# Placement of the Pool engine's low-half split of a projection weight chunk within the first layer's opening norm

A Trainium2 kernel in raw Bass, reviewed for correctness before it was run.

## The reference

~~~python
import math
import jax, jax.numpy as jnp
from jax import lax
import numpy as np
D_MODEL = 1024
BATCH = 1
SEQ = 256
DEPTH = 2
DEC_BATCH = 1
DEC_SEQ = 512
PAST_LEN = 128
GRID_W = 64
HEAD_DIM = 64
AXIAL_DIM = HEAD_DIM // 2
GQA_HEADS = 8
GQA_KV_HEADS = 2
GQA_GROUP = GQA_HEADS // GQA_KV_HEADS
DIFF_HEADS = 4
DIFF_V_DIM = 2 * HEAD_DIM
GQA_Q = GQA_HEADS * HEAD_DIM
GQA_KV = GQA_KV_HEADS * HEAD_DIM
DIFF_QK = DIFF_HEADS * 2 * HEAD_DIM
DIFF_V = DIFF_HEADS * DIFF_V_DIM
MIX_WIDTH = GQA_Q + DIFF_V
IN_WIDTH = GQA_Q + 2 * GQA_KV + 2 * DIFF_QK + DIFF_V
SPLITS = (GQA_Q, GQA_Q + GQA_KV, GQA_Q + 2 * GQA_KV, GQA_Q + 2 * GQA_KV + DIFF_QK, GQA_Q + 2 * GQA_KV + 2 * DIFF_QK)
D_FF = ((8 * D_MODEL + 3 * 256 - 1) // (3 * 256)) * 256
ROPE_THETA = 10000.0
Q_BLOCK = 128
NORM_EPS = 1e-6
DIFF_NORM_EPS = 1e-5
kernel_name = "hybrid_gqa_axial_diffattn_encoder"
def rms_norm(x, g, eps):
    xf = x.astype(jnp.float32)
    y = xf * lax.rsqrt(jnp.mean(xf * xf, axis=-1, keepdims=True) + eps)
    return (y * g.astype(jnp.float32)).astype(x.dtype)
def rope_angles(pos, dim):
    inv = ROPE_THETA ** (-jnp.arange(0, dim, 2, dtype=jnp.float32) / dim)
    ang = pos.astype(jnp.float32)[:, None] * inv[None, :]
    return jnp.cos(ang), jnp.sin(ang)
def apply_rope(x, cos, sin):
    half = x.shape[-1] // 2
    shp = (1, x.shape[1]) + (1,) * (x.ndim - 3) + (half,)
    c = cos.reshape(shp).astype(x.dtype)
    s = sin.reshape(shp).astype(x.dtype)
    x1, x2 = x[..., :half], x[..., half:]
    return jnp.concatenate([x1 * c - x2 * s, x1 * s + x2 * c], axis=-1)
def to_blocks(a):
    B, S = a.shape[:2]
    return jnp.moveaxis(a.reshape((B, S // Q_BLOCK, Q_BLOCK) + a.shape[2:]), 1, 0)
def from_blocks(o):
    o = jnp.moveaxis(o, 0, 1)
    return o.reshape((o.shape[0], o.shape[1] * o.shape[2]) + o.shape[3:])
def gqa_attention(q, k, v):
    scale = HEAD_DIM ** -0.5
    def block(qb):
        s = jnp.einsum('bqkgd,bskd->bkgqs', qb, k).astype(jnp.float32) * scale
        p = jax.nn.softmax(s, axis=-1).astype(v.dtype)
        return jnp.einsum('bkgqs,bskd->bqkgd', p, v)
    return from_blocks(lax.map(block, to_blocks(q)))
def diff_attention(q1, q2, k1, k2, v, lam):
    scale = HEAD_DIM ** -0.5
    def block(qs):
        q1b, q2b = qs
        s1 = jnp.einsum('bqhd,bshd->bhqs', q1b, k1).astype(jnp.float32) * scale
        s2 = jnp.einsum('bqhd,bshd->bhqs', q2b, k2).astype(jnp.float32) * scale
        p = (jax.nn.softmax(s1, axis=-1) - lam * jax.nn.softmax(s2, axis=-1)).astype(v.dtype)
        return jnp.einsum('bhqs,bshe->bqhe', p, v)
    return from_blocks(lax.map(block, (to_blocks(q1), to_blocks(q2))))
def encoder_layer(x, layer_idx, axial_cs, seq_cs, w_in, w_out, attn_norm, gqa_q_norm, gqa_k_norm,
                  lq1, lk1, lq2, lk2, diff_sub_norm, ffn_norm, w_gate_up, w_down):
    B, S, _ = x.shape
    (row_c, row_s, col_c, col_s) = axial_cs
    (t_c, t_s) = seq_cs
    h = rms_norm(x, attn_norm, NORM_EPS)
    proj = h @ w_in
    q_g, k_g, v_g, q_d, k_d, v_d = jnp.split(proj, SPLITS, axis=-1)
    q_g = rms_norm(q_g.reshape(B, S, GQA_HEADS, HEAD_DIM), gqa_q_norm, NORM_EPS)
    k_g = rms_norm(k_g.reshape(B, S, GQA_KV_HEADS, HEAD_DIM), gqa_k_norm, NORM_EPS)
    v_g = v_g.reshape(B, S, GQA_KV_HEADS, HEAD_DIM)
    def axial(a):
        return jnp.concatenate([apply_rope(a[..., :AXIAL_DIM], row_c, row_s),
                                apply_rope(a[..., AXIAL_DIM:], col_c, col_s)], axis=-1)
    q_g = axial(q_g).reshape(B, S, GQA_KV_HEADS, GQA_GROUP, HEAD_DIM)
    k_g = axial(k_g)
    o_g = gqa_attention(q_g, k_g, v_g).reshape(B, S, GQA_Q)
    q_d = apply_rope(q_d.reshape(B, S, DIFF_HEADS, 2, HEAD_DIM), t_c, t_s)
    k_d = apply_rope(k_d.reshape(B, S, DIFF_HEADS, 2, HEAD_DIM), t_c, t_s)
    v_d = v_d.reshape(B, S, DIFF_HEADS, DIFF_V_DIM)
    lambda_init = 0.8 - 0.6 * math.exp(-0.3 * layer_idx)
    lam = (jnp.exp(jnp.sum(lq1.astype(jnp.float32) * lk1.astype(jnp.float32)))
           - jnp.exp(jnp.sum(lq2.astype(jnp.float32) * lk2.astype(jnp.float32))) + lambda_init)
    o_d = diff_attention(q_d[..., 0, :], q_d[..., 1, :], k_d[..., 0, :], k_d[..., 1, :], v_d, lam)
    o_d = (rms_norm(o_d, diff_sub_norm, DIFF_NORM_EPS) * (1.0 - lambda_init)).reshape(B, S, DIFF_V)
    x = x + jnp.concatenate([o_g, o_d], axis=-1) @ w_out
    h = rms_norm(x, ffn_norm, NORM_EPS)
    gate, up = jnp.split(h @ w_gate_up, 2, axis=-1)
    return x + (jax.nn.silu(gate) * up) @ w_down
def encoder_trunk(x, w_in, w_out, attn_norm, gqa_q_norm, gqa_k_norm, diff_lambda_q1, diff_lambda_k1,
                  diff_lambda_q2, diff_lambda_k2, diff_sub_norm, ffn_norm, w_gate_up, w_down, final_norm):
    S = x.shape[1]
    rows = S // GRID_W
    row = jnp.repeat(jnp.arange(rows, dtype=jnp.int32), GRID_W)
    col = jnp.tile(jnp.arange(GRID_W, dtype=jnp.int32), rows)
    t = jnp.arange(S, dtype=jnp.int32)
    row_c, row_s = rope_angles(row, AXIAL_DIM)
    col_c, col_s = rope_angles(col, AXIAL_DIM)
    t_c, t_s = rope_angles(t, HEAD_DIM)
    for l in range(DEPTH):
        x = encoder_layer(x, l, (row_c, row_s, col_c, col_s), (t_c, t_s), w_in[l], w_out[l], attn_norm[l],
                          gqa_q_norm[l], gqa_k_norm[l], diff_lambda_q1[l], diff_lambda_k1[l],
                          diff_lambda_q2[l], diff_lambda_k2[l], diff_sub_norm[l], ffn_norm[l],
                          w_gate_up[l], w_down[l])
    return rms_norm(x, final_norm, NORM_EPS)
def setup_inputs(seed: int = 0) -> dict:
    key = jax.random.key(seed)
    ks = jax.random.split(key, 18)
    f32 = jnp.float32
    def gain(k, shape):
        return 1.0 + 0.02 * jax.random.normal(k, shape, f32)
    return {
        "x_prompt": jax.random.normal(ks[0], (BATCH, SEQ, D_MODEL), f32),
        "x_sample": jax.random.normal(ks[1], (DEC_BATCH, DEC_SEQ, D_MODEL), f32),
        "w_in": jax.random.normal(ks[2], (DEPTH, D_MODEL, IN_WIDTH), f32) * D_MODEL ** -0.5,
        "w_out": jax.random.normal(ks[3], (DEPTH, MIX_WIDTH, D_MODEL), f32) * MIX_WIDTH ** -0.5,
        "attn_norm": gain(ks[4], (DEPTH, D_MODEL)),
        "gqa_q_norm": gain(ks[5], (DEPTH, HEAD_DIM)),
        "gqa_k_norm": gain(ks[6], (DEPTH, HEAD_DIM)),
        "diff_lambda_q1": 0.1 * jax.random.normal(ks[7], (DEPTH, HEAD_DIM), f32),
        "diff_lambda_k1": 0.1 * jax.random.normal(ks[8], (DEPTH, HEAD_DIM), f32),
        "diff_lambda_q2": 0.1 * jax.random.normal(ks[9], (DEPTH, HEAD_DIM), f32),
        "diff_lambda_k2": 0.1 * jax.random.normal(ks[10], (DEPTH, HEAD_DIM), f32),
        "diff_sub_norm": gain(ks[11], (DEPTH, DIFF_V_DIM)),
        "ffn_norm": gain(ks[12], (DEPTH, D_MODEL)),
        "w_gate_up": jax.random.normal(ks[13], (DEPTH, D_MODEL, 2 * D_FF), f32) * D_MODEL ** -0.5,
        "w_down": jax.random.normal(ks[14], (DEPTH, D_FF, D_MODEL), f32) * D_FF ** -0.5,
        "final_norm": gain(ks[15], (D_MODEL,)),
    }
def reference(x_prompt, x_sample, w_in, w_out, attn_norm, gqa_q_norm, gqa_k_norm, diff_lambda_q1,
              diff_lambda_k1, diff_lambda_q2, diff_lambda_k2, diff_sub_norm, ffn_norm, w_gate_up, w_down,
              final_norm):
    y_prompt = encoder_trunk(x_prompt, w_in, w_out, attn_norm, gqa_q_norm, gqa_k_norm, diff_lambda_q1,
                             diff_lambda_k1, diff_lambda_q2, diff_lambda_k2, diff_sub_norm, ffn_norm,
                             w_gate_up, w_down, final_norm)
    y_sample = encoder_trunk(x_sample, w_in, w_out, attn_norm, gqa_q_norm, gqa_k_norm, diff_lambda_q1,
                             diff_lambda_k1, diff_lambda_q2, diff_lambda_k2, diff_sub_norm, ffn_norm,
                             w_gate_up, w_down, final_norm)
    return (y_prompt, y_sample)
_drawn_inputs = setup_inputs
def setup_inputs(seed=0):
    import zlib
    import numpy as np
    out = dict(_drawn_inputs(seed))
    spreads = {}
    factors = {'gqa_q_norm': 8.0,
     'gqa_k_norm': 8.0,
     'diff_lambda_q2': 4.136,
     'diff_sub_norm': 3.656,
     'ffn_norm': 3.2,
     'final_norm': 2.842}
    for name, (base, spread) in spreads.items():
        noise = np.random.default_rng([zlib.crc32(name.encode()), seed]).standard_normal(out[name].shape)
        drawn = base * np.exp(spread * noise) if base else spread * noise
        out[name] = __import__('jax').numpy.asarray(drawn.astype(out[name].dtype))
    for name, factor in factors.items():
        out[name] = (out[name] * factor).astype(out[name].dtype)
    return out
~~~

## The kernel before

This version passed the check below.

Parts that the change does not touch are left out, as marked.

~~~python
import concourse.bass as bass
from concourse import mybir
from contextlib import ExitStack
F32 = mybir.dt.float32
F32R = mybir.dt.float32r
BF16 = mybir.dt.bfloat16
F16 = mybir.dt.float16
ALU = mybir.AluOpType
ACT = mybir.ActivationFunctionType
AX = mybir.AxisListType
P = 128
D = 1024
KT = D // P
T_PROMPT, T_SAMPLE = 2, 4
T = T_PROMPT + T_SAMPLE
TOK = T * P
HALF_TOK = TOK // 2
L = 2
HD = 64
DIFF_V = 512
FF = 2816
FT = FF // P
EPS, SUB_EPS = 1e-6, 1e-5
PAIRS = 8
COLS = 512
PROJ = [(512, 256, 4, 2), (0, 512, 2, 8), (768, 512, 2, 8), (1280, 512, 2, 8), (1792, 512, 2, 0)]
G_KV, G_Q, G_DQ, G_DK, G_DV = range(5)
FIRST_BLOCK = [8, 0, 4, 10]
N_BLOCKS = [2, 4, 4, 4]
CHUNKS_IN = sum(KT // k for _, _, k, _ in PROJ)
CHUNKS_OUT = 2 * KT // 2
CHUNKS = CHUNKS_IN + CHUNKS_OUT
SPLIT_CHUNKS = CHUNKS_IN + 6
OUT_R = 4
ORDER = [0, 1, 3, 4, 2, 5]
POS = {_t: _i for _i, _t in enumerate(ORDER)}
OUT_UNITS = [(0, 0), (1, 0), (0, 1), (1, 1), (3, 0), (3, 1), (4, 0), (4, 1), (2, 0), (2, 1), (5, 1), (5, 0)]
ROW_DONE = {_t: max(_u for _u, _v in enumerate(OUT_UNITS) if _v[0] == _t) for _t in range(6)}
STEPS = PAIRS * 6
GROUPED = PAIRS // 2 * 6
RAW = 2
SPLIT = 2
assert CHUNKS % RAW == 0
GROUPS = [2, 4, 4, 4, 4, 4]
FIRST = [sum(GROUPS[:_g]) for _g in range(len(GROUPS))]
LAST_G = len(GROUPS) - 1
assert sum(GROUPS) == FT
GROUP = 4
RING = 8
RING_SLOT = [4, 5, 6, 7, 0, 1, 2, 3]
BANK_X, BANK_Y, BANK_Z = (0, 3), (1, 4), (2, 5)
DOWN_BANK = [6, 7, 2, 5, 3, 4]
LAST_BANK = [0, 1, 2, 5, 3, 4]
# ... lines 54 to 78 left out
OPERANDS = OUT_R + 7 * FT + 2 * FT
# ... lines 80 to 95 left out
LOADS = [[] for _ in range(4)]
# ... lines 97 to 103 left out
SOURCE = {}
# ... lines 105 to 119 left out
USED_AT = []
# ... lines 121 to 123 left out
LAST_USED = [(0, 3), (1, 1)]
A11, A12, S1, S2, S3, A22, S4 = range(7)
BLOCKS = [(A11, 0), (A12, 0), (A11, 1), (A12, 1), (S1, 0), (A22, 0), (S2, 0), (S3, 0), (S4, 0), (A22, 1), (S1, 1),
          (S2, 1), (A11, 2), (A12, 2), (S3, 1), (S4, 1), (S1, 2), (A22, 2), (S2, 2), (S3, 2), (S4, 2)]
EVENT = {_b: _e for _e, _b in enumerate(BLOCKS)}
OUT_BANKS = 5
BLOCK_BANK = [5 + _e % 3 if _e < 15 else 6 + _e % 2 for _e in range(len(BLOCKS))]
BLOCK_BEFORE = [max([_i for _i in range(_e) if BLOCK_BANK[_i] == BLOCK_BANK[_e]], default=None) for _e in range(len(BLOCKS))]
# ... lines 132 to 136 left out
BLOCK_AT = {b: max(e for e, (bb, _) in enumerate(BLOCKS) if bb == b) for b in range(7)}
P_SCALE = 2.0 ** 14
MAP_SCALE = 2.0 ** 6
def seq_of(t):
    return (0, T_PROMPT * P, t) if t < T_PROMPT else (T_PROMPT * P, T_SAMPLE * P, t - T_PROMPT)
def build(nc, x_prompt, x_sample, w_in, w_out, gqa_q_norm, gqa_k_norm, lam_vectors, sub_gains, gains, w_gate_up,
          w_down, ident_c, rope_c, laminit_c, y_prompt, y_sample):
    ctx = ExitStack()
    with ctx:
        def sb(name, shape, dt=F32, where=ctx):
            return where.enter_context(nc.sbuf_tensor(name, shape, dt))
        class Signal:
            def __init__(self, name, per, credit=0):
                self.sem = ctx.enter_context(nc.semaphore(name))
# ... lines 151 to 257 left out
        bank = ctx.enter_context(nc.psum_tensor("bank", [P, 8, 512], F32))
        BANK_T = 6
        BANK_PT, BANK_O, BANK_M = 4, 6, 7
        BANK_FILL = 7
# ... lines 262 to 283 left out
        hT_hi_done = Signal("hT_hi_done", 2 * T)
        hT_lo_done = Signal("hT_lo_done", 2 * T)
        s12_done = Signal("s12_done", 6)
        s34_done = Signal("s34_done", 6)
        block_tr = Signal("block_tr", len(BLOCKS))
        block_hi = Signal("block_hi", len(BLOCKS))
        block_lo = Signal("block_lo", len(BLOCKS))
        layer_consts = Signal("layer_consts", 1)
        proj_done = Signal("proj_done", 5 * T)
        headsq_done = Signal("headsq_done", 2 * T)
        hss_done = Signal("hss_done", 2 * T)
        hms_done = Signal("hms_done", 2 * T)
        hrstd_done = Signal("hrstd_done", 2 * T)
        scaled = Signal("scaled", 2 * T)
        copied = Signal("copied", 2 * T)
        rope_t_done = Signal("rope_t_done", 4 * T)
        rot_ready = Signal("rot_ready", 4 * T)
        rot_tr = Signal("rot_tr", 4 * T)
        qkT_done = Signal("qkT_done", 4 * T)
        v0_done = Signal("v0_done", 2 * T)
        v_rest = Signal("v_rest", 2 * T)
        v1_done = Signal("v1_done", 2 * T)
        v2_done = Signal("v2_done", 2 * T)
        qk_hi_done = Signal("qk_hi_done", 4 * PAIRS)
        qk_split = Signal("qk_split", 4 * PAIRS)
        scores_done = Signal("scores_done", 2 * PAIRS * T)
        max_done = Signal("max_done", PAIRS * T)
        exp_done = Signal("exp_done", 2 * PAIRS * T)
        inv_done = Signal("inv_done", PAIRS * T)
        ratio_done = Signal("ratio_done", 4 * T)
        p_comb = Signal("p_comb", 4 * T)
        pT_tr = [Signal("pT_tr0", PAIRS * T), Signal("pT_tr1", 4 * T)]
        pT_hi = [Signal("pT_hi0", PAIRS * T), Signal("pT_hi1", 4 * T)]
        pT_lo = [Signal("pT_lo0", PAIRS * T), Signal("pT_lo1", 4 * T)]
        o_done = Signal("o_done", PAIRS * T)
        oss_done = Signal("oss_done", 4 * T)
        oms_done = Signal("oms_done", 4 * T)
        orstd_done = Signal("orstd_done", 4 * T)
        mix_gqa = Signal("mix_gqa", 4 * T, credit=2)
        o_taken = Signal("o_taken", 4 * T, credit=1)
        mix_diff = Signal("mix_diff", 4 * T)
        mix_tr = Signal("mix_tr", 2 * PAIRS)
        mixT_hi_done = Signal("mixT_hi_done", 2 * PAIRS)
        mixT_lo_done = Signal("mixT_lo_done", 2 * PAIRS, credit=1)
        fill_done = Signal("fill_done", 2 * T)
        out_done = Signal("out_done", 2 * T)
        late_used = Signal("late_used", 3)
        ff_loaded = [Signal(f"ff_loaded{s}", len(LOADS[s])) for s in range(4)]
        t_done = Signal("t_done", 4 * FT)
        ff_hi = Signal("ff_hi", OPERANDS)
        ff_lo = Signal("ff_lo", OPERANDS)
        ff_used = Signal("ff_used", USED_AT[-1])
        last_done = Signal("last_done", 2 * T)
        last_used = Signal("last_used", len(LAST_USED))
        p1_kept = Signal("p1_kept", FT)
        c11_done = Signal("c11_done", FT)
        u2_kept = Signal("u2_kept", FT)
        u3_kept = Signal("u3_kept", FT)
        c22_done = Signal("c22_done", FT)
        c12_done = Signal("c12_done", FT)
        silu1_done = Signal("silu1_done", FT)
        silu2_done = Signal("silu2_done", FT)
        act_ready = Signal("act_ready", FT)
        actT_hi_done = Signal("actT_hi_done", FT)
        actT_lo_done = Signal("actT_lo_done", FT)
        y_stored = [Signal(f"y_stored{s}", 0) for s in range(3)]
        USED = {}
        for g, (_, _, k, _) in enumerate(PROJ):
            for kk in range(0, KT, k):
                USED[len(USED)] = (proj_done, g * T + T - 1) if kk == KT - k else (w_used, None)
        for c in range(2):
            USED[len(USED)] = (w_used, None)
            USED[len(USED)] = (fill_done, c * T + T - 1)
        count = 0
        for n in USED:
            if USED[n][1] is None:
                USED[n] = (w_used, count)
                count += 1
        assert count == w_used.per
        block = ctx.enter_context(nc.Block())
        def spread(ap, axis, n):
            shape = list(ap.shape)
            return ap.unsqueeze(axis).broadcast_to(shape[:axis] + [n] + shape[axis:])
        def loaded(l, s, what):
            return (l * len(LOADS[s]) + (LOADS[s].index(what) + 1)) * 16
        def down_added(g, c, t):
            return (4 + 2 * g + c) * T + down_order(c).index(t)
        def out_added(u):
            return 2 * T + u
        def last_added(u):
            return (4 + 2 * LAST_G) * T + u
        def one(ap):
            return ap.rearrange("p o c -> p (o c)")
        def at(i, n=1):
            return bass.ds(i, n)
        PARTS = (slice(0, T_PROMPT * P), slice(T_PROMPT * P, TOK))
        win = w_in.rearrange("l (k p) c -> l p k c", p=P)
        wout = w_out.rearrange("l (k p) c -> l p k c", p=P)
        wgu = w_gate_up.rearrange("l (k p) c -> l p k c", p=P)
        wdn = w_down.rearrange("l (k p) c -> l p k c", p=P)
        def load_x(engine, t):
            src = x_prompt[0, t * P:(t + 1) * P, :] if t < T_PROMPT else \
                x_sample[0, (t - T_PROMPT) * P:(t - T_PROMPT + 1) * P, :]
            engine.dma_start(x[:, t, :], src).then_inc(x_loaded[t].sem, 16)
        def row(ap):
            return ap.partition_broadcast(P)
        @block.sync
        def _(sp):
            load_x(sp, 0)
            sp.dma_start(ident[:, :], ident_c).then_inc(ident_loaded.sem, 16)
            def load(l, n, src, k, cols):
                if n < RAW and l:
                    sp.wait_ge(ff_lo.sem, ff_lo.at(l - 1, operand(FT - 1, 3 if n else 4)))
                elif n >= CHUNKS - RAW:
                    sp.wait_ge(ff_lo.sem, ff_lo.at(l, 2 * (n - CHUNKS + RAW) + 1))
                elif n >= RAW:
                    sp.wait_ge(w_lo_done.sem, w_lo_done.at(l, n - RAW))
                sp.dma_start(w_raw[n % RAW][:, :].rearrange("p (k c) -> p k c", k=k),
                             src.rearrange("l p k c -> (l p) k c")).then_inc(w_loaded[n % RAW].sem, 16)
            def load_tile(l, j):
                for u in range(2):
                    s = u + (0 if j % 2 else 2)
                    if j == 0:
                        sp.wait_ge(qk_split.sem, qk_split.at(l, 4 * PAIRS - 1))
                    elif j == 1:
                        sp.wait_ge(w_lo_done.sem, w_lo_done.at(l, SPLIT_CHUNKS - RAW + u))
                    elif group_before(j - 1) is not None:
                        g = group_before(j - 1)
                        c, kk = divmod(GROUPS[g] - 2 + u, GROUPS[g] // 2)
                        sp.wait_ge(ff_lo.sem, ff_lo.at(l, down_operand(g, c, 2 * kk + 1)))
                    else:
                        sp.wait_ge(ff_lo.sem, ff_lo.at(l, operand(j - 2, 3 if u else 4)))
                    sp.dma_start(raw_of(s)[:, :].rearrange("p (k c) -> p k c", k=KT),
                                 wgu[at(l), :, :, j * P + u * FF:(j + 1) * P + u * FF].rearrange(
                                     "l p k c -> (l p) k c")).then_inc(ff_loaded[s].sem, 16)
            def load_down(l, g):
                n = GROUPS[g]
                f0 = FIRST[g]
                for i in range(n):
                    c, kk = divmod(i, n // 2)
                    s = down_slot(g, i)
                    if i < 2:
                        sp.wait_ge(ff_lo.sem, ff_lo.at(l, operand(FT - 2 if g == LAST_G else f0 + n - 1, 3 if i else 4)))
                    else:
                        sp.wait_ge(ff_lo.sem, ff_lo.at(l, down_operand(g, 0, 0) + (2 * (i - 2) + 1)))
                    sp.dma_start(raw_of(s)[:, :].rearrange("p (k c) -> p k c", k=2),
                                 wdn[at(l), :, f0 + 2 * kk:f0 + 2 * kk + 2, c * COLS:(c + 1) * COLS].rearrange(
                                     "l p k c -> (l p) k c")).then_inc(ff_loaded[s].sem, 16)
            for l in range(L):
                n = 0
                for c0, cols, k, _ in PROJ:
                    for kk in range(0, KT, k):
                        load(l, n, win[at(l), :, kk:kk + k, c0:c0 + cols], k, cols)
                        n += 1
                        if l == 0 and n <= RAW:
                            for t in ((3,), (4, 5))[n - 1]:
                                load_x(sp, t)
                for kk, c in ((0, 0), (2, 0), (0, 1), (2, 1), (4, 0), (6, 0), (4, 1), (6, 1)):
                    load(l, n, wout[at(l), :, kk:kk + 2, c * COLS:(c + 1) * COLS], 2, COLS)
                    n += 1
                for j in range(FT):
                    load_tile(l, j)
                    if group_before(j) is not None:
                        load_down(l, group_before(j))
                load_down(l, LAST_G)
            for t in range(T):
                dst = y_prompt[0, t * P:(t + 1) * P, :] if t < T_PROMPT else \
                    y_sample[0, (t - T_PROMPT) * P:(t - T_PROMPT + 1) * P, :]
                sp.wait_ge(h_ready.sem, h_ready.at(L, t))
                sp.dma_start(dst, h_row[:, t % 3, :]).then_inc(y_stored[t % 3].sem, 16)
            for s in range(3):
                sp.wait_ge(y_stored[s].sem, 16 * T // 3)
        @block.gpsimd
        def _(pool):
            def lambda_loads():
                pool.dma_start(lam_in[:, :, :, :].rearrange("p i l d -> p (i l d)"),
                               row(lam_vectors.rearrange("i l d -> (i l d)"))).then_inc(lam_loaded.sem, 16)
                pool.dma_start(laminit[:, :, :], laminit_c).then_inc(laminit_loaded.sem, 16)
            def later_loads():
                for i, src in enumerate((gqa_q_norm, gqa_k_norm)):
                    pool.dma_start(qk_gain[:, i, :, :].rearrange("p l d -> p (l d)"),
                                   row(src.rearrange("l d -> (l d)"))).then_inc(const_loaded.sem, 16)
                pool.dma_start(sub_all[:, :], sub_gains).then_inc(const_loaded.sem, 16)
                pool.dma_start(rope[:, :, :, :], rope_c).then_inc(const_loaded.sem, 16)
            pool.memset(neg_half[:, :], -0.5).then_inc(pool_consts.sem, 1)
            pool.memset(eps_col[:, :], EPS).then_inc(pool_consts.sem, 1)
            def inverse_rms(l, e, sums, sums_ready, mean, mean_ready, out, out_ready, eps):
                pool.wait_ge(sums_ready.sem, sums_ready.at(l, e))
                pool.tensor_tensor(mean, sums, eps, ALU.add).then_inc(mean_ready.sem, 1)
                pool.wait_ge(mean_ready.sem, mean_ready.at(l, e))
                pool.tensor_tensor(out, mean, neg_half[:, 0:out.shape[1]], ALU.pow).then_inc(out_ready.sem, 1)
            def row_rms(l, m, t):
                e = T + POS[t] if m else t
                c = slice(t, t + 1)
                inverse_rms(l, e, ss[:, c], ss_done, ms[:, c], ms_done, rstd[:, c], rstd_done, eps_col[:, 0:1])
            def norm(l, m):
                for t in range(T):
                    row_rms(l, m, t)
                    if l == 0 and t == 3:
                        lambda_loads()
            def third_row(l, p):
                r1, r2 = h_rows[:, p, :], h_rows[:, p + 3, :]
                pool.wait_ge(s12_done.sem, s12_done.at(l, 2 * p + 1))
                pool.tensor_tensor(r2[:, 0:COLS], r2[:, COLS:D], r1[:, 0:COLS], ALU.subtract).then_inc(s34_done.sem, 1)
            def fourth_row(l, p):
                r1 = h_rows[:, p, :]
                pool.wait_ge(block_tr.sem, block_tr.at(l, EVENT[A12, p]))
                pool.tensor_tensor(r1[:, COLS:D], r1[:, COLS:D], r1[:, 0:COLS],
                                   ALU.subtract).then_inc(s34_done.sem, 1)
            def first_combinations(l, j):
                gs, us = (0, 1) if j % 2 else (2, 3)
                gate, up = raw_of(gs), raw_of(us)
                pool.wait_ge(ff_loaded[us].sem, loaded(l, us, ("up", j)))
                pool.wait_ge(ff_lo.sem, ff_lo.at(l, operand(j, 1)))
                pool.tensor_tensor(gate[:, 0:COLS], up[:, 0:COLS], gate[:, 0:COLS],
                                   ALU.subtract).then_inc(t_done.sem, 1)
                pool.wait_ge(t_done.sem, t_done.at(l, combination(j, 0)))
                pool.tensor_tensor(up[:, 0:COLS], up[:, COLS:2 * COLS], up[:, 0:COLS],
                                   ALU.subtract).then_inc(t_done.sem, 1)
            def second_combinations(l, j):
                gs, us = (0, 1) if j % 2 else (2, 3)
                gate, up = raw_of(gs), raw_of(us)
                pool.wait_ge(ff_lo.sem, ff_lo.at(l, operand(j, 5)))
                pool.tensor_tensor(gate[:, 0:COLS], up[:, COLS:2 * COLS], gate[:, 0:COLS],
                                   ALU.subtract).then_inc(t_done.sem, 1)
                pool.wait_ge(t_done.sem, t_done.at(l, combination(j, 2)))
                pool.wait_ge(ff_lo.sem, ff_lo.at(l, operand(j, 2)))
                pool.tensor_tensor(gate[:, COLS:2 * COLS], gate[:, COLS:2 * COLS], gate[:, 0:COLS],
                                   ALU.subtract).then_inc(t_done.sem, 1)
            def split_low(l, p, part, i, b):
                cols = PARTS[part]
                hi, lo = ((q_hi, q_lo), (k_hi, k_lo))[i]
                pool.wait_ge(qk_hi_done.sem, qk_hi_done.at(l, p * 4 + (2 * part + i)))
                pool.tensor_tensor(lo[:, cols], one(qkT[:, at(b), cols]), hi[:, cols].bitcast(F32),
                                   ALU.subtract).then_inc(qk_split.sem, 1)
            def split_both(l, p, part, i, b):
                cols = PARTS[part]
                hi = (q_hi, k_hi)[i]
                pool.wait_ge(scores_done.sem, scores_done.at(l, ((p - 1) * T + (5 if part else 1)) * 2 + 1))
                pool.tensor_copy(hi[:, cols], one(qkT[:, at(b), cols])).then_inc(qk_hi_done.sem, 1)
                split_low(l, p, part, i, b)
            def chunk_low(l, n):
                pool.wait_ge(w_hi_done.sem, w_hi_done.at(l, n))
                pool.tensor_tensor(w_lo[n % SPLIT][:, :], w_raw[n % RAW][:, :], w_hi[n % SPLIT][:, :].bitcast(F32),
                                   ALU.subtract).then_inc(w_lo_done.sem, 1)
            def split_chunk(l, n):
                pool.wait_ge(w_loaded[n % RAW].sem, (l * (CHUNKS // RAW) + n // RAW + 1) * 16)
                pool.wait_ge(USED[n - SPLIT][0].sem, USED[n - SPLIT][0].at(l, USED[n - SPLIT][1]))
                pool.tensor_copy(w_hi[n % SPLIT][:, :], w_raw[n % RAW][:, :]).then_inc(w_hi_done.sem, 1)
                chunk_low(l, n)
            def head_rms(l, p, t):
                c = slice(t, t + 1)
                inverse_rms(l, (p - 4) * T + t, oss[:, c], oss_done, oms[:, c], oms_done, orstd[:, c], orstd_done,
                            eps_row[:, c])
                pool.wait_ge(orstd_done.sem, orstd_done.at(l, (p - 4) * T + t))
                pool.wait_ge(o_taken.sem, o_taken.at(l, (p - 4) * T + t))
                pool.tensor_scalar(mix[:, t, :], mix[:, t, :], orstd[:, c], None, ALU.mult).then_inc(mix_diff.sem, 1)
            pool.wait_ge(pool_consts.sem, 2)
            for l in range(L):
                norm(l, 0)
                if l == 0:
                    chunk_low(l, 1)
                    later_loads()
                pool.wait_ge(h_ready.sem, h_ready.at(l, T - 1))
                pool.dma_start(gain[:, :],
                               row(gains[at(l * 2 + 1), :].rearrange("o c -> (o c)"))).then_inc(gain_loaded.sem, 16)
                for g in range(2):
                    heads = PROJ[g][3]
                    for t in range(T):
                        e = g * T + t
                        b = t % 2
                        if e >= 2:
                            pool.wait_ge(scaled.sem, scaled.at(l, e - 2))
                        inverse_rms(l, e, hss[:, b, 0:heads], hss_done, hms[:, b, 0:heads], hms_done,
                                    hrstd[:, b, 0:heads], hrstd_done, eps_col[:, 0:heads])
                for part in range(2):
                    split_low(l, 0, part, 0, 0)
                    split_low(l, 0, part, 1, 8)
                for p in range(4):
                    for part in range(2):
                        split_both(l, p + 1, part, 0, p + 1)
                        split_both(l, p + 1, part, 1, 8 + (p + 1) // 2 if p < 3 else 10)
                    if p < 2:
                        split_chunk(l, CHUNKS_IN + p)
                for p in range(4, PAIRS):
                    for t in range(T):
                        head_rms(l, p, t)
                        if p == 5 and t in (3, 4):
                            chunk_low(l, CHUNKS_IN + t - 1)
                        if t in (0, 2) and p < PAIRS - 1:
                            split_low(l, p + 1, t // 2, 0, p + 1)
                            split_low(l, p + 1, t // 2, 1, p + 7)
                row_rms(l, 1, 0)
                row_rms(l, 1, 1)
                row_rms(l, 1, 3)
                third_row(l, 0)
                row_rms(l, 1, 4)
                fourth_row(l, 0)
                third_row(l, 1)
                row_rms(l, 1, 2)
                fourth_row(l, 1)
                first_combinations(l, 0)
                row_rms(l, 1, 5)
                first_combinations(l, 1)
                second_combinations(l, 0)
                third_row(l, 2)
                fourth_row(l, 2)
                pool.wait_ge(h_ready.sem, h_ready.at(l, 2 * T - 1))
                pool.dma_start(gain[:, :],
                               row(gains[at(l * 2 + 2), :].rearrange("o c -> (o c)"))).then_inc(gain_loaded.sem, 16)
            norm(L, 0)
        @block.scalar
        def _(act):
            def high(l, n0, turn, used, event):
                act.wait_ge(w_loaded[n0 % RAW].sem, (l * (CHUNKS // RAW) + (turn + 1)) * 16)
                if used is not None:
                    act.wait_ge(used.sem, used.at(l, event))
                act.activation(w_hi[n0 % SPLIT][:, :], w_raw[n0 % RAW][:, :], ACT.Copy).then_inc(w_hi_done.sem, 1)
            def high_at(l, n):
                if n < SPLIT:
                    used, event = (last_used, n - len(LAST_USED)) if l else (None, 0)
                else:
                    used, event = USED[n - SPLIT]
                high(l, n, (n if n < CHUNKS_IN + 4 else n + 2) // RAW, used, event)
            def output_high(l, r):
                n = CHUNKS_IN + 4 + r // 2
                act.wait_ge(w_loaded[n % RAW].sem, (l * (CHUNKS // RAW) + n // RAW + 1) * 16)
                act.activation(ring_of(r)[0], w_raw[n % RAW][:, r % 2 * COLS:(r % 2 + 1) * COLS],
                               ACT.Copy).then_inc(ff_hi.sem, 1)
            def operand_high(l, r):
                s, what, off, made = SOURCE[r]
                act.wait_ge(ff_loaded[s].sem, loaded(l, s, what))
                if made is not None:
                    act.wait_ge(t_done.sem, t_done.at(l, made))
                if r < RING - 1:
                    act.wait_ge(late_used.sem, late_used.at(l, r - OUT_R))
                elif r == RING - 1:
                    act.wait_ge(out_done.sem, out_done.at(l, 2 * T - 2))
                elif r - RING == OUT_R - 1:
                    act.wait_ge(out_done.sem, out_done.at(l, 2 * T - 1))
                else:
                    act.wait_ge(ff_used.sem, ff_used.at(l, USED_AT[r - RING] - 1))
                act.activation(ring_of(r)[0], raw_of(s)[:, off:off + COLS], ACT.Copy).then_inc(ff_hi.sem, 1)
            act.dma_start(gain[:, :], row(gains[0, :])).then_inc(first_gain_loaded.sem, 16)
            for t in range(1, 3):
                load_x(act, t)
            act.wait_ge(pool_consts.sem, 1)
            act.activation(hms[:, 0, :], neg_half[:, :], ACT.Exp)
            def row_squares(l, m, t):
                if m:
                    act.wait_ge(x_added.sem, x_added.at(l, out_added(ROW_DONE[t])))
                elif l:
                    act.wait_ge(x_added.sem, x_added.at(l - 1, last_added(2 * t + 1)))
                else:
                    act.wait_ge(x_loaded[t].sem, 16)
                if t:
                    act.wait_ge(ss_done.sem, ss_done.at(l, T + POS[t] - 1 if m else t - 1))
                act.activation(junk, x[:, t, :], ACT.Square, scale=D ** -0.5,
                               accum_out=ss[:, t:t + 1]).then_inc(ss_done.sem, 1)
            def transposed_high(l, t):
                for b in range(2):
                    e = 2 * t + b
                    act.wait_ge(h_tr.sem, h_tr.at(l, e))
                    act.activation(hT_hi[:, 4 * b:4 * b + 4, t * P:(t + 1) * P],
                                   bank[:, BANK_T + b, :].rearrange("p (k q) -> p k q", q=P),
                                   ACT.Copy).then_inc(hT_hi_done.sem, 1)
            def early_squares(l, m):
                for t in range(3):
                    row_squares(l, m, t)
            def norm(l, *chunks):
                for t in range(T):
                    transposed_high(l, t)
                    if t < 2:
                        high_at(l, chunks[t])
                    if t + 3 < T:
                        row_squares(l, 0, t + 3)
            def block_high(l, e):
                b, p = BLOCKS[e]
                act.wait_ge(block_tr.sem, block_tr.at(l, e))
                act.activation(block_of(b)[0][:, :, p * P:(p + 1) * P],
                               bank[:, BLOCK_BANK[e], :].rearrange("p (k q) -> p k q", q=P),
                               ACT.Copy).then_inc(block_hi.sem, 1)
            def ffn_norm(l):
                row_squares(l, 1, 0)
                row_squares(l, 1, 1)
                block_high(l, 0)
                block_high(l, 1)
                row_squares(l, 1, 3)
                block_high(l, 2)
                block_high(l, 3)
                row_squares(l, 1, 4)
                for e in range(4, 8):
                    block_high(l, e)
                row_squares(l, 1, 2)
                operand_high(l, OUT_R)
                block_high(l, 8)
                block_high(l, 9)
                operand_high(l, OUT_R + 1)
                block_high(l, 10)
                block_high(l, 11)
                operand_high(l, OUT_R + 2)
                operand_high(l, OUT_R + 3)
                block_high(l, 12)
                block_high(l, 13)
                row_squares(l, 1, 5)
                block_high(l, 14)
                operand_high(l, OUT_R + 4)
                keep_p1(l, 0)
                block_high(l, 15)
                operand_high(l, OUT_R + 5)
                block_high(l, 16)
                block_high(l, 17)
                keep_p1(l, 1)
                operand_high(l, OUT_R + 6)
                operand_high(l, OUT_R + 7)
                block_high(l, 18)
                block_high(l, 19)
                operand_high(l, OUT_R + 8)
                block_high(l, 20)
                operand_high(l, OUT_R + 9)
                operand_high(l, OUT_R + 10)
            def keep_p1(l, j):
                act.wait_ge(ff_used.sem, ff_used.at(l, USED_AT[operand(j, 1)] - 1))
                if j >= 2:
                    act.wait_ge(actT_lo_done.sem, actT_lo_done.at(l, j - 2))
                act.activation(tile_part(j, 0), bank[:, BANK_X[j % 2], 0:HALF_TOK], ACT.Copy).then_inc(p1_kept.sem, 1)
            def keep_u2(l, j):
                act.wait_ge(ff_used.sem, ff_used.at(l, USED_AT[operand(j, 6)] - 1))
                if j >= 2:
                    act.wait_ge(act_ready.sem, act_ready.at(l, j - 2))
                act.activation(tile_part(j, 2), bank[:, BANK_X[j % 2], 0:HALF_TOK], ACT.Copy).then_inc(u2_kept.sem, 1)
            def keep_u3(l, j):
                act.wait_ge(ff_used.sem, ff_used.at(l, USED_AT[operand(j, 7)] - 1))
                act.activation(tile_part(j, 3), bank[:, BANK_X[j % 2], 0:HALF_TOK], ACT.Copy).then_inc(u3_kept.sem, 1)
            def silu_first(l, j):
                act.wait_ge(c11_done.sem, c11_done.at(l, j))
                act.activation(tile_part(j, 0), tile_part(j, 0), ACT.Silu).then_inc(silu1_done.sem, 1)
            def silu_second(l, j):
                act.wait_ge(ff_used.sem, ff_used.at(l, USED_AT[operand(j, 4)] - 1))
                if j >= 2:
                    act.wait_ge(actT_lo_done.sem, actT_lo_done.at(l, j - 2))
                act.activation(tile_part(j, 1), bank[:, BANK_X[j % 2], 0:HALF_TOK],
                               ACT.Silu).then_inc(silu2_done.sem, 1)
            def act_high(l, j):
                k = j % GROUP
                if j >= GROUP:
                    g, kk = group_of(j - GROUP)
                    act.wait_ge(ff_used.sem, ff_used.at(l, USED_AT[down_operand(g, 1, kk)] - 1))
                act.wait_ge(act_ready.sem, act_ready.at(l, j))
                act.activation(actT_hi[:, k, :], gate_pair(j), ACT.Copy).then_inc(actT_hi_done.sem, 1)
            def copy_qkT(l, g, t):
                e = g * T + t
                act.wait_ge(rot_tr.sem, rot_tr.at(l, e))
                nb, b0 = N_BLOCKS[g], FIRST_BLOCK[g]
                act.activation(qkT[:, b0:b0 + nb, t * P:(t + 1) * P],
                               bank[:, BANK_T + t % 2, 0:nb * P].rearrange("p (k q) -> p k q", q=P), ACT.Copy,
                               scale=HD ** -0.5 if g in (G_Q, G_DQ) else 1.0).then_inc(qkT_done.sem, 1)
            def head_squares(l, g, t):
                e = g * T + t
                heads = PROJ[g][3]
                if e:
                    act.wait_ge(hss_done.sem, hss_done.at(l, e - 1))
# ... lines 746 to 768 left out
            def exp(l, e, t, h):
                S = seq_of(t)[1]
# ... lines 771 to 929 left out
        def _(dve):
# ... lines 931 to 1078 left out
            def rotate(l, g, t):
# ... lines 1080 to 1082 left out
                W = heads * HD
# ... lines 1084 to 1111 left out
            def row_max(l, e, t):
                S = seq_of(t)[1]
# ... lines 1114 to 1124 left out
            def combine(l, p, t):
                S = seq_of(t)[1]
# ... lines 1127 to 1851 left out
_INS = ["x_prompt", "x_sample", "w_in", "w_out", "gqa_q_norm", "gqa_k_norm", "lam_vectors", "sub_gains", "gains",
        "w_gate_up", "w_down"]
_OUTS = [(1, T_PROMPT * P, D), (1, T_SAMPLE * P, D)]
# ... lines 1855 to 1872 left out
def kernel(**inputs):
# ... lines 1874 to 1883 left out
    for name, a in [(n, inputs[n]) for n in _INS] + list(_shape_constants().items()):
        a = _np.ascontiguousarray(a)
        arrays[f"in_{name}_dram"] = a
        args.append(nc.dram_tensor(f"in_{name}_dram", a.shape, _mybir.dt.from_np(a.dtype), kind="ExternalInput").ap())
    for i, shape in enumerate(_OUTS):
        args.append(nc.dram_tensor(f"out_{i}_dram", shape, _mybir.dt.float32, kind="ExternalOutput").ap())
# ... lines 1890 to 1893 left out
~~~

## The change

In layer 0 the Pool engine makes the low half of weight chunk 1, the second half of the key/value projection. The change issues that subtraction after the inverse RMS of row 3 and the lambda loads, instead of after all six rows. The low half is then ready sooner, so the second half of the key/value projection and the reload of the second raw buffer can start earlier. The arithmetic and the later layers stay as they were.

~~~diff
--- before.py
+++ after.py
@@ -480,8 +480,9 @@
                 for t in range(T):
                     row_rms(l, m, t)
                     if l == 0 and t == 3:
                         lambda_loads()
+                        chunk_low(l, 1)
             def third_row(l, p):
                 r1, r2 = h_rows[:, p, :], h_rows[:, p + 3, :]
                 pool.wait_ge(s12_done.sem, s12_done.at(l, 2 * p + 1))
                 pool.tensor_tensor(r2[:, 0:COLS], r2[:, COLS:D], r1[:, 0:COLS], ALU.subtract).then_inc(s34_done.sem, 1)
@@ -541,9 +542,8 @@
             pool.wait_ge(pool_consts.sem, 2)
             for l in range(L):
                 norm(l, 0)
                 if l == 0:
-                    chunk_low(l, 1)
                     later_loads()
                 pool.wait_ge(h_ready.sem, h_ready.at(l, T - 1))
                 pool.dma_start(gain[:, :],
                                row(gains[at(l * 2 + 1), :].rearrange("o c -> (o c)"))).then_inc(gain_loaded.sem, 16)
~~~

## The check

The check is the build for the chip, then a run in the instruction-level simulator with its race detector on. The run must end, and the outputs must be finite and agree with the reference within bounds. The ways it can end:

A. it passes
B. a data race: two accesses to the same memory (SBUF, PSUM or DRAM) that nothing orders, a PSUM bank conflict among them
C. a semaphore race: a wait that different increments can meet, or an increment or clear that is not ordered with a wait and can change what the wait sees
D. deadlock or hang: instructions wait on each other for ever, whether the build finds the cycle, the simulator stops, or the run times out
E. NaN or inf turns up in an output or on the way
F. wrong values: finite, but they differ from the reference by more than the check allows
G. a read of memory that was never written or still holds another tile's data, or an access out of bounds
H. the build refuses the kernel: no space, an operand or instruction that the hardware rules do not allow, or a check of the builder such as low-precision accumulation
I. the chip stops the program with an error

## The review, before the run

**What moves.** Pool's layer-0 order was `row_rms` 0–5 with `lambda_loads()` after row 3, then `chunk_low(0, 1)`, then `later_loads()`. Now `chunk_low(0, 1)` sits between row 3 and row 4. The guard `l == 0 and t == 3` holds once, since `norm(1, 0)` and `norm(L, 0)` fail it. The number of increments of `w_lo_done` is therefore unchanged.

**Deadlock.** `chunk_low` waits for `w_hi_done.at(0, 1)`.
- ACT gives that in `norm` at t=1, after `transposed_high(l, 0)`, the first `high_at`, `row_squares` of row 3 and `transposed_high(l, 1)`.
- These need rows 0 and 1 normalised and transposed, `x_loaded[3]`, and chunk 1 loaded. SP issues all of those loads before its first `w_lo_done` wait.
- None of them needs `rstd` of row 4 or 5.
- `h_row` is a ring of three, so DVE cannot write row 4 before row 1 has been transposed. DVE therefore cannot be stuck on row 4 ahead of the work that frees chunk 1. No cycle found.

**Data of chunk 1.** The operands are `w_raw[1]`, `w_hi[1]` and `w_lo[1]`. `w_raw[1]` and `w_hi[1]` are written before `w_hi_done` reaches 2. `w_lo[1]` has no earlier user in layer 0. SP refills `w_raw[1]` with chunk 3 only after `w_lo_done.at(l, 1)`. Safe if that count means what it says.

**Row statistics.** `ss`, `ms` and `rstd` columns are per row, and `ms_done` and `rstd_done` keep their order on Pool. Rows 4 and 5 only come later. Lambda and constant loads keep their order. Safe.

**The count on `w_lo_done`: least trust.** This is one semaphore for all split chunks, and its waits read it as an ordered count.
- Pool shows no `chunk_low(l, 0)`, so chunk 0's low half must come from another engine, almost certainly DVE in the omitted lines. Increments 1 and 2 then come from two engines. The overview page of the Trainium skill says that engines run their own streams and meet only at semaphores.
- SP waits for value 1 before it loads chunk 2 into `w_raw[0]`: `sp.wait_ge(w_lo_done.sem, w_lo_done.at(l, n - RAW))` with n=2. TensorE presumably waits for value 1 before it uses `w_lo[0]`. If Pool's increment can come first, either wait passes while DVE is still reading `w_raw[0]` or writing `w_lo[0]`.

**Old order.** Pool had passed `ss_done` of row 5. ACT produces that only after `transposed_high(l, 2)`, which needs row 2's transposes. Those reuse banks 6 and 7, so they need DVE's low half of row 1's transposes, and they need row 2 itself from DVE. A DVE stream that makes chunk 0's low half around rows 0–2 has issued it before these, so increment 1 precedes increment 2.

**New order.** Pool's last evidence is `ss_done` of row 3 and `w_hi_done` = 2. The second follows `transposed_high(l, 1)`, which proves only that DVE has normalised row 1 and, through the bank reuse, finished the low half of row 0's transposes.
- `w_hi_done` = 1 itself comes after `transposed_high(l, 0)`. The natural place for DVE's chunk-0 subtraction is therefore just after row 0's low half, which is past the point that the new chain proves.
- `w_hi_done.at(0, 1)` orders the two high copies on ACT, but says nothing about the low half of chunk 0.
- `chunk_low` has no wait on `w_lo_done.at(l, 0)`.

In simulated time DVE probably finishes first, so values may well come out right. A detector that looks at ordering would still object to a wait that either increment can meet.

The suspicion closes if DVE subtracts chunk 0 before the low half of row 0's transposes, or if TensorE consumes chunk 0 before it transposes row 1. The lines shown suggest neither.

**Numerics, shapes, build.** The same instruction with the same operands runs on the same engine. Nothing new here.

Chances: A 0.35, B 0.08, C 0.50, D 0.03, E 0.005, F 0.02, G 0.005, H 0.005, I 0.005.

Forecast: C.

## The result

The version failed with a semaphore race.

~~~text
SemaphoreRace: Pool (I-462) increments semaphore 115:w_lo_done from 1 to 2 and is not ordered after SP (I-60)'s wait for it >= 1, which can be met by DVE (I-5048) (incremented it to 1) and also by this update: on hardware the wait may pass after either.
~~~

## The repair

A later version passed the same check. Against the failing version:

~~~diff
--- before.py
+++ after.py
@@ -475,18 +475,19 @@
             def row_rms(l, m, t):
                 e = T + POS[t] if m else t
                 c = slice(t, t + 1)
                 inverse_rms(l, e, ss[:, c], ss_done, ms[:, c], ms_done, rstd[:, c], rstd_done, eps_col[:, 0:1])
             def norm(l, m):
                 for t in range(T):
                     row_rms(l, m, t)
                     if l == 0 and t == 3:
                         lambda_loads()
+                        pool.wait_ge(w_lo_done.sem, w_lo_done.at(l, 0))
                         chunk_low(l, 1)
             def third_row(l, p):
                 r1, r2 = h_rows[:, p, :], h_rows[:, p + 3, :]
                 pool.wait_ge(s12_done.sem, s12_done.at(l, 2 * p + 1))
                 pool.tensor_tensor(r2[:, 0:COLS], r2[:, COLS:D], r1[:, 0:COLS], ALU.subtract).then_inc(s34_done.sem, 1)
             def fourth_row(l, p):
                 r1 = h_rows[:, p, :]
                 pool.wait_ge(block_tr.sem, block_tr.at(l, EVENT[A12, p]))
                 pool.tensor_tensor(r1[:, COLS:D], r1[:, COLS:D], r1[:, 0:COLS],
~~~

## Why

**The fault.** `w_lo_done` is one counter for all split weight chunks, and its waits treat its value as the number of chunks finished in order. In layer 0 the first two increments come from two engines. The message shows DVE (I-5048) taking it to 1 and Pool (I-462) taking it from 1 to 2.

Pool's instruction is the moved `chunk_low(l, 1)`, whose `tensor_tensor` ends in `.then_inc(w_lo_done.sem, 1)`. DVE's would be chunk 0's low half. Its code is left out, but the Pool code shown makes no low half of chunk 0, and the repair waits for `w_lo_done.at(l, 0)`.

**The wait that two increments can meet.** For n from `RAW` to `CHUNKS - RAW - 1`, SP loads chunk n after `sp.wait_ge(w_lo_done.sem, w_lo_done.at(l, n - RAW))`. With n = 2 and `RAW` = 2 in layer 0, that is a wait for 1, the value the message gives for I-60. It should mean that chunk 0's low half is done, so that `w_raw[0]` may take chunk 2. Only DVE's increment carries that meaning, but the counter cannot tell whose increment made it 1.

**What the move lost.** ACT's `norm` fixes what Pool knows:
- t=0: `transposed_high` of row 0, the first high copy, `row_squares` of row 3.
- t=1: `transposed_high` of row 1, the second high copy, `row_squares` of row 4.
- t=2: `transposed_high` of row 2, `row_squares` of row 5.

Before the change, Pool reached `chunk_low(l, 1)` after `row_rms` of row 5, so it had passed `ss_done` for row 5. ACT gives that only after row 2's transposes. The passing run shows that the checker found the order it needs there.

After the change, Pool holds `ss_done` for row 3 and `w_hi_done.at(l, 1)`. That high copy comes before `transposed_high` of row 2, so the evidence tied to row 2 is gone. The wait on `w_hi_done` puts Pool after ACT's two high copies and, by the checker's message, does not put it after DVE's subtraction. In the simulated run DVE still came first; the checker objects that nothing forces it.

**The repair.** It adds one line in front of the moved call, `pool.wait_ge(w_lo_done.sem, w_lo_done.at(l, 0))`. Pool cannot issue its subtraction, nor raise the counter, until the counter has reached 1. At that point only DVE's increment can have brought it there. SP's wait for 1 can then no longer be met by Pool's update alone.

This is a cure and not a silencing: the required order now stands in the program. The call keeps its new place after row 3, so the early position itself was not the fault. The missing order was. Nothing else changed between the failing and the passing version. The price is that Pool's rows 4 and 5 may wait for DVE's chunk 0.

Moving `chunk_low` back after `norm` also passes, as the earlier version shows. Giving each of the two raw buffers its own low-half counter would be another way; not run.

**Not settled.** DVE's and TensorE's lines around this point are left out. Which link carried the old order (row 2's normalised row, its transposes, or the reuse of PSUM banks) therefore cannot be read off. Whether TensorE has waits with the same ambiguity is also not shown; the message names SP's alone.

## On a chip

It could do harm: if Pool's increment came first, SP would start the load of chunk 2 into `w_raw[0]` while DVE might still be subtracting from it, and chunk 0's low half could then be wrong. This rests on SP's wait in the code and on the Trainium skill's architecture overview, which says that engines run in parallel and are ordered only through semaphores. No run shows the harm, and in the simulated run DVE incremented first.

## The review in hindsight

The review was right on letter and cause. The deciding step was to ask who raises `w_lo_done` the first time: "Pool shows no `chunk_low(l, 0)`, so chunk 0's low half must come from another engine". It then worked out SP's wait for n=2 as a wait for 1, the very wait that the message names.

The second good step was to compare what Pool had proved before and after the move. It found that `ss_done` of row 5 implied row 2's transposes, while `w_hi_done` = 2 implies only row 1's. It also named the missing wait, "`chunk_low` has no wait on `w_lo_done.at(l, 0)`", which is the line the repair adds.

It held it probable that DVE would finish first in simulated time, and the message's "from 1 to 2" agrees. The placement of DVE's subtraction was an inference from ACT's order, worded as the natural place and not as a fact, and DVE's lines are left out, so it is still not confirmed. No real flaw.

## What to carry to other kernels

When an instruction that raises a shared counter is moved earlier, list every engine that raises that counter and find what orders consecutive increments from different engines. That order may have come only from unrelated waits which the instruction used to stand behind, as `ss_done` of row 5 did here. If the move drops them, let the later producer wait for the earlier count before it does its work, after checking that only the earlier increments can bring the counter to that count and that the new wait closes no cycle. A simulated run in which the increments happen in the right order does not show that they are ordered.
